# A change to a kernel

A Trainium2 kernel in Tile. Each change is traced through the code before it is run; then its result is given, and at the end why.

## The inputs

From the reference program:

~~~python
D_MODEL = 1024
BATCH = 1
SEQ = 1024
DEPTH = 4
N_MIXERS = 3
EPS = 1e-6
N_GLA = (DEPTH + 2) // 3
N_SGU = (DEPTH + 1) // 3
N_FOX = DEPTH // 3
GLA_HEADS = 4
GLA_DK = D_MODEL // (2 * GLA_HEADS)
GLA_DV = D_MODEL // GLA_HEADS
GLA_KD = GLA_HEADS * GLA_DK
GLA_VD = GLA_HEADS * GLA_DV
GLA_RANK = 16
GLA_NORMALIZER = 16.0
GLA_CHUNK = 64
GLA_IN = 2 * GLA_KD + 2 * GLA_VD + GLA_RANK
SGU_WIDTH = D_MODEL
SGU_GROUPS = 4
SGU_GDIM = SGU_WIDTH // SGU_GROUPS
SGU_CHUNK = 128
SGU_IN = 3 * SGU_WIDTH
FOX_HEADS = 16
FOX_DH = 64
FOX_AD = FOX_HEADS * FOX_DH
FOX_BLOCK = 128
FOX_IN = 4 * FOX_AD + FOX_HEADS
FORGET_BIAS_INIT = 2.0
kernel_name = "hybrid_gla_sgu_fox_trunk"
_drawn_inputs = setup_inputs
def setup_inputs(seed: int = 0) -> dict:
    key = jax.random.key(seed)
    ks = jax.random.split(key, 32)
    D = D_MODEL
    nrm = lambda k, shape, s: jax.random.normal(k, shape, jnp.float32) * s
    return {
        "x": nrm(ks[0], (BATCH, SEQ, D), 1.0),
        "c": nrm(ks[1], (BATCH, D), 1.0),
        "norm_pre_g": 1.0 + nrm(ks[2], (DEPTH, D), 0.1),
        "norm_post_g": 1.0 + nrm(ks[3], (DEPTH, D), 0.1),
        "w_mod": nrm(ks[4], (DEPTH, D, 3 * D), D ** -0.5),
        "b_mod": nrm(ks[5], (DEPTH, 3 * D), 0.01),
        "gla_w_in": nrm(ks[6], (N_GLA, D, GLA_IN), D ** -0.5),
        "gla_w_a2": nrm(ks[7], (N_GLA, GLA_RANK, GLA_KD), GLA_RANK ** -0.5),
        "gla_b_a": nrm(ks[8], (N_GLA, GLA_KD), 0.1),
        "gla_g_head": 1.0 + nrm(ks[9], (N_GLA, GLA_HEADS, GLA_DV), 0.1),
        "gla_w_out": nrm(ks[10], (N_GLA, GLA_VD, D), GLA_VD ** -0.5),
        "sgu_w_in": nrm(ks[11], (N_SGU, D, SGU_IN), D ** -0.5),
        "sgu_ln_g": 1.0 + nrm(ks[12], (N_SGU, SGU_WIDTH), 0.1),
        "sgu_ln_b": nrm(ks[13], (N_SGU, SGU_WIDTH), 0.1),
        "sgu_w_s": nrm(ks[14], (N_SGU, SGU_GROUPS, SGU_CHUNK, SGU_CHUNK), SGU_CHUNK ** -0.5),
        "sgu_b_s": 1.0 + nrm(ks[15], (N_SGU, SGU_GROUPS, SGU_CHUNK), 0.1),
        "sgu_w_out": nrm(ks[16], (N_SGU, SGU_WIDTH, D), SGU_WIDTH ** -0.5),
        "fox_w_in": nrm(ks[17], (N_FOX, D, FOX_IN), D ** -0.5),
        "fox_b_f": FORGET_BIAS_INIT + nrm(ks[18], (N_FOX, FOX_HEADS), 0.1),
        "fox_g_q": 1.0 + nrm(ks[19], (N_FOX, FOX_DH), 0.1),
        "fox_g_k": 1.0 + nrm(ks[20], (N_FOX, FOX_DH), 0.1),
        "fox_w_out": nrm(ks[21], (N_FOX, FOX_AD, D), FOX_AD ** -0.5),
    }
def setup_inputs(seed=0):
    import zlib
    import numpy as np
    out = dict(_drawn_inputs(seed))
    spreads = {}
    factors = {'fox_b_f': 25.896, 'fox_g_q': 2.889, 'fox_g_k': 2.991}
    for name, (base, spread) in spreads.items():
        noise = np.random.default_rng([zlib.crc32(name.encode()), seed]).standard_normal(out[name].shape)
        drawn = base * np.exp(spread * noise) if base else spread * noise
        out[name] = __import__('jax').numpy.asarray(drawn.astype(out[name].dtype))
    for name, factor in factors.items():
        out[name] = (out[name] * factor).astype(out[name].dtype)
    return out
~~~

## The kernel

This version passes the check below. Parts that the changes do not touch are left out, as marked.

~~~python
from contextlib import ExitStack
import concourse.bass as bass
import concourse.tile as tile
from concourse import mybir
from concourse.masks import make_identity
from concourse._compat import with_exitstack
F32 = mybir.dt.float32
F32R = mybir.dt.float32r
U32 = mybir.dt.uint32
AF = mybir.ActivationFunctionType
ALU = mybir.AluOpType
AX = mybir.AxisListType
P = 128
SEQ = 1024
D = 1024
NT = SEQ // P
KT = D // P
EPS = 1e-6
BIG = 1.0e30
GLA_H, GLA_DK, GLA_DV = 4, 128, 256
LEVELS = (64, 32, 16, 8, 4, 2, 1)
FOX_H, FOX_DH = 16, 64
class Trunk:
    def __init__(self, ctx, tc, a, out, layers):
        self.tc, self.nc, self.a, self.out, self.layers = tc, tc.nc, a, out, layers
        PS = bass.MemoryType.PSUM
        pool = lambda name, bufs, **kw: ctx.enter_context(tc.tile_pool(name=name, bufs=bufs, **kw))
# ... lines 28 to 30 left out
        self.sp = pool("sp", 29)
        self.tp = pool("tp", 2)
        self.mp = pool("mp", 4)
        self.pj = pool("pj", 3, space=PS)
        self.pm = pool("pm", 3, space=PS)
        self.pb = pool("pb", 2, space=PS)
        self.dp = pool("dp", 1, space=bass.MemoryType.DRAM)
        self.n = 0
        self.bg = []
        self.wseq, self.wdone, self.wnext = [], [], 0
        self.filler, self.pace, self.due = [], 1, 0
    def nm(self, s):
        self.n += 1
        return f"{s}_{self.n}"
    def s2(self, shape, dt=F32):
        return self.sp.tile([P] + shape, dt, tag="s2", name=self.nm("s2"))
    def s2f(self, shape, dt=F32):
        return self.sp.tile([P] + shape, dt, tag="s2", name=self.nm("s2"))
    def small(self, shape, dt=F32, tag="sm", bufs=None):
        return self.mp.tile([P] + shape, dt, tag=tag, name=self.nm(tag), bufs=bufs)
    def ps(self, tag="pj"):
        p = {"pj": self.pj, "pm": self.pm, "pb": self.pb}[tag]
        return p.tile([P, 512], F32, tag=tag, name=self.nm(tag))
    def setup(self):
        nc, cp, a = self.nc, self.cp, self.a
        self.ident = cp.tile([P, P], F32, name="ident")
        make_identity(nc, self.ident)
        self.ones = cp.tile([P, P], F32, name="ones")
        nc.vector.memset(self.ones, 1.0)
        self.half = cp.tile([P, 8], F32, name="neghalf")
        nc.vector.memset(self.half, -0.5)
        self.junk = cp.tile([P, 256], mybir.dt.bfloat16, name="junk")
        L = a["norm_pre_g"].shape[0]
        rows = cp.tile([P, P], F32, name="rows")
# ... lines 65 to 67 left out
        def put(key, ap, cnt):
            nonlocal n
            nc.sync.dma_start(out=rows[n:n + cnt, 0:ap.shape[1]], in_=ap)
            self.vcol[key] = n
            n += cnt
# ... lines 73 to 84 left out
        pt = self.ps("pm")
        nc.tensor.transpose(pt[:, 0:P], rows, self.ident)
        self.vec = cp.tile([P, P], F32, name="vec")
        nc.vector.tensor_copy(self.vec, pt[:, 0:P])
        c0 = self.vcol["c"]
        th = cp.tile([P, KT], F32, name="cth")
        nc.scalar.activation(th, self.vec[:, c0:c0 + KT], AF.Tanh, scale=0.5)
        nc.vector.scalar_tensor_tensor(th, th, 1.0, self.vec[:, c0:c0 + KT], op0=ALU.add, op1=ALU.mult)
        self.cond = cp.tile([P, KT], F32, name="cond")
        nc.vector.tensor_scalar(self.cond, th, 0.5, None, op0=ALU.mult)
        g0 = self.vcol["ghead"]
        self.ghalf = cp.tile([P, 16], F32, name="ghalf")
        nc.vector.tensor_scalar(self.ghalf, self.vec[:, g0:g0 + 16], 0.5, None, op0=ALU.mult)
        self.lmask = cp.tile([P, len(LEVELS), P], U32, name="lmask")
        self.upper = cp.tile([P, P], F32, name="upper")
# ... lines 100 to 110 left out
        for li in range(len(LEVELS)):
            nc.vector.tensor_tensor(self.lmask[:, li, :], same[li], same[li + 1], op=ALU.subtract)
        self.cmix = [cp.tile([P, 2, P], F32, name=f"cmix{i}") for i in range(2)]
        self.turn = 0
        for t in self.cmix:
            nc.gpsimd.memset(t, 0.0)
        self.hTh = self.hp.tile([P, KT, SEQ], F32R, name="hTh")
        self.hTl = self.hp.tile([P, KT, SEQ], F32R, name="hTl")
        self.xd = [self.dp.tile([SEQ, D], F32, name=f"xd{i}") for i in range(max(1, len(self.layers) - 1))]
        self.yd = [self.dp.tile([SEQ, D], F32, name=f"yd{i}") for i in range(len(self.layers))]
# ... lines 121 to 123 left out
    def mod_pieces(self, l, cols, eng, wide=False):
        nc, a = self.nc, self.a
        if cols[0] < 4:
            self.G[l] = self.cp.tile([P, KT], F32, name=f"G{l}")
            self.SH[l] = self.cp.tile([P, KT], F32, name=f"SH{l}")
        else:
            self.gg[l] = self.cp.tile([P, D], F32, tag="gg", name=f"gg{l}", bufs=1)
        G, SH, gg = self.G[l], self.SH[l], self.gg[l]
        pieces = []
        def col(j):
            st = {}
            def begin():
                acc = self.sp.tile([P, 512], F32, tag="md", name=self.nm("md"), bufs=3)
                nc.gpsimd.memset(acc, 0.0)
                nc.sync.dma_start(out=acc[0:1, :], in_=a["b_mod"][l:l + 1, j * 512:(j + 1) * 512])
                st["acc"] = acc
            def step(kp):
                w = [self.s2([512]) if wide else self.sp.tile([P, 512], F32, tag="md", name=self.nm("md"), bufs=3)
                     for _ in range(2)]
                for i in range(2):
                    kt = 2 * kp + i
                    nc.sync.dma_start(out=w[i], in_=a["w_mod"][l, kt * P:(kt + 1) * P, j * 512:(j + 1) * 512])
                    e = eng[j % len(eng)]
                    e.scalar_tensor_tensor(st["acc"], w[i], self.cond[:, kt:kt + 1], st["acc"],
                                           op0=ALU.mult, op1=ALU.add)
# ... lines 149 to 151 left out
                    pt = self.ps("pm")
# ... lines 153 to 166 left out
                    pt = self.ps("pm")
# ... lines 168 to 174 left out
        return pieces
    def background(self, n):
        for _ in range(min(n, len(self.bg))):
            self.bg.pop(0)()
    def load_w(self, srcs):
        nc = self.nc
        ncol = sum(s.shape[1] for s in srcs)
        parts = []
        for p4 in range(2):
            raw = self.wp.tile([P, 4, ncol], F32, tag="wraw", name=self.nm("wraw"), bufs=2)
# ... lines 185 to 190 left out
            hi = self.wp.tile([P, 4, ncol], F32R, tag="whl", name=self.nm("whi"))
            lo = self.wp.tile([P, 4, ncol], F32R, tag="whl", name=self.nm("wlo"))
# ... lines 193 to 195 left out
        return lambda kt: (parts[kt // 4][0][:, kt % 4, :], parts[kt // 4][1][:, kt % 4, :])
    def plan(self, srcs):
        self.wseq.append(srcs)
    def getw(self):
        while len(self.wdone) < min(self.wnext + 2, len(self.wseq)):
            self.wdone.append(self.load_w(self.wseq[len(self.wdone)]))
        w = self.wdone[self.wnext]
        self.wnext += 1
        return w
    def mm3(self, ps, lh, ll, rh, rl, first, last):
        nc = self.nc
        nc.tensor.matmul(ps, lh, rh, start=first, stop=False)
        nc.tensor.matmul(ps, lh, rl, start=False, stop=False)
        nc.tensor.matmul(ps, ll, rh, start=False, stop=last)
    def proj_tok(self, w, t, ncol, c0=0):
        ps = self.ps("pj")
        ts = slice(t * P, (t + 1) * P)
        for kt in range(KT):
            wh, wl = w(kt)
            self.mm3(ps[:, 0:ncol], self.hTh[:, kt, ts], self.hTl[:, kt, ts],
                     wh[:, c0:c0 + ncol], wl[:, c0:c0 + ncol], kt == 0, kt == KT - 1)
        return ps
    def tick(self):
        self.due += self.pace
        while self.due >= 1:
            self.due -= 1
            self.step()
    def step(self):
        while self.filler and next(self.filler[0], self) is self:
            self.filler.pop(0)
    def drain(self):
        while self.filler:
            self.step()
        self.due = 0
    def fill(self, gen, pace=1):
        self.filler.append(gen)
        self.pace = pace
    def proj_feat(self, w, c0, hf, between=None):
        ps = self.ps("pj")
        ts = slice(hf * 512, (hf + 1) * 512)
        for kt in range(KT):
            wh, wl = w(kt)
            self.mm3(ps, wh[:, c0:c0 + P], wl[:, c0:c0 + P], self.hTh[:, kt, ts], self.hTl[:, kt, ts],
                     kt == 0, kt == KT - 1)
            if between is not None and kt == 3:
                between()
        return ps
    def rsq(self, ss, n, scale, bias=EPS):
        nc = self.nc
        r = self.small([n], tag=f"r{n}")
        nc.gpsimd.tensor_scalar(r, ss, scale, bias, op0=ALU.mult, op1=ALU.add)
        nc.gpsimd.tensor_tensor(r, r, self.half[:, 0:1].to_broadcast([P, n]) if n > 8 else self.half[:, 0:n], op=ALU.pow)
        return r
    def entry_n(self, xt):
        nc = self.nc
        ss = self.small([1], tag="ss1")
        xn = self.tp.tile([P, D], F32, tag="x", name=self.nm("xn"), bufs=4)
        nc.scalar.activation(xn, xt, AF.Square, accum_out=ss)
        r = self.rsq(ss, 1, 1.0 / D)
        nc.vector.tensor_scalar(xn, xt, r, None, op0=ALU.mult)
        return xn
    def entry_a(self, xn):
        nc = self.nc
        pts = []
        for k4 in range(2):
            pt = self.ps("pm")
            for i in range(4):
                kt = k4 * 4 + i
                nc.tensor.transpose(pt[:, i * P:(i + 1) * P], xn[:, kt * P:(kt + 1) * P], self.ident)
            pts.append(pt)
        return pts
    def entry_b(self, l, t, k4, src, h32):
        nc = self.nc
        G, SH = self.G[l], self.SH[l]
        ks, ts = slice(k4 * 4, (k4 + 1) * 4), slice(t * P, (t + 1) * P)
        for i in range(4):
            kt = k4 * 4 + i
            if i < 2:
                nc.vector.tensor_scalar(h32[:, i, :], src[:, i * P:(i + 1) * P], G[:, kt:kt + 1], SH[:, kt:kt + 1],
                                        op0=ALU.mult, op1=ALU.add)
            else:
                nc.scalar.activation(h32[:, i, :], src[:, i * P:(i + 1) * P], AF.Identity, scale=G[:, kt:kt + 1],
                                     bias=SH[:, kt:kt + 1])
        hi = self.hTh[:, ks, ts]
        nc.scalar.copy(hi, h32)
        e = nc.vector if k4 else nc.gpsimd
        e.tensor_tensor(self.hTl[:, ks, ts], h32, hi.bitcast(F32), op=ALU.subtract)
    def entry(self, l, t, xn):
        for k4, pt in enumerate(self.entry_a(xn)):
            self.entry_b(l, t, k4, pt, self.s2([4, P]))
    def plan_out(self, w_out):
        for _ in range(2):
            for cb in range(4):
                self.plan([w_out[:, cb * 256:(cb + 1) * 256]])
    def out_proj(self, li, l, x_src):
        nc = self.nc
        nxt = self.layers[li + 1] if li + 1 < len(self.layers) else None
        for hf in range(2):
            o = [[self.s2([512]) for _ in range(2)] for _ in range(4)]
            ss = [self.small([4], tag="so4", bufs=8) for _ in range(4)]
            for cb in range(4):
                w = self.getw()
                for t in range(4):
                    ps = self.proj_tok(w, hf * 4 + t, 256)
                    with self.tc.high_priority():
                        nc.vector.tensor_tensor(o[t][cb // 2][:, (cb % 2) * 256:(cb % 2) * 256 + 256], ps[:, 0:256],
                                                self.gg[l][:, cb * 256:(cb + 1) * 256], op=ALU.mult)
                        nc.scalar.activation(self.junk, ps[:, 0:256], AF.Square, accum_out=ss[t][:, cb:cb + 1])
                    self.tick()
                self.background(1)
            self.drain()
            self.fill(self.post(li, nxt, hf, o, ss, x_src))
        if nxt is None:
            self.drain()
    def post(self, li, nxt, hf, o, ss, x_src):
        nc = self.nc
        dst = self.out if nxt is None else self.xd[li]
        def load(t):
            xt = self.tp.tile([P, D], F32, tag="x", name=self.nm("x"), bufs=4)
            nc.sync.dma_start(out=xt, in_=x_src[(hf * 4 + t) * P:(hf * 4 + t + 1) * P, :])
            return xt
        def head(t, xt):
            tt = hf * 4 + t
            s1 = self.small([1], tag="ss1")
            nc.vector.reduce_sum(s1, ss[t], axis=AX.X)
            r = self.rsq(s1, 1, 1.0 / D)
            for c in range(2):
                cs = slice(c * 512, (c + 1) * 512)
                nc.vector.scalar_tensor_tensor(xt[:, cs], o[t][c], r, xt[:, cs], op0=ALU.mult, op1=ALU.add)
            nc.sync.dma_start(out=dst[tt * P:(tt + 1) * P, :], in_=xt)
            return None if nxt is None else self.entry_n(xt)
        def tail(t, xn):
            if nxt is not None:
                self.entry(nxt, hf * 4 + t, xn)
        xt = [load(0), load(1)]
        prev = None
        for t in range(4):
            xn = head(t, xt[t])
            if t < 2:
                xt.append(load(t + 2))
            yield
            if prev is not None:
                tail(t - 1, prev)
                yield
            prev = xn
        tail(3, prev)
        yield
    def split_feat(self, li, hf, kept, kts=range(KT)):
        nc = self.nc
        ts = slice(hf * 512, (hf + 1) * 512)
        for kt in kts:
            if kt in kept:
                y = kept[kt][hf]
            else:
                y = self.s2([512])
                nc.sync.dma_start(out=y, in_=self.yd[li][kt * P:(kt + 1) * P, ts])
            nc.scalar.copy(self.hTh[:, kt, ts], y)
            e = nc.vector if kt % 2 else nc.gpsimd
            e.tensor_tensor(self.hTl[:, kt, ts], y, self.hTh[:, kt, ts].bitcast(F32), op=ALU.subtract)
            yield
    def split_tok(self, li, t, kept, yscale):
        nc = self.nc
        ts = slice(t * P, (t + 1) * P)
        ya, yb = self.s2([512]), self.s2([256])
        nc.sync.dma_start(out=ya, in_=self.yd[li][ts, 0:512])
        nc.sync.dma_start(out=yb, in_=self.yd[li][ts, 512:768])
        for k4 in range(2):
            pt = self.ps("pm")
# ... lines 364 to 378 left out
    def gla(self, li, l, x_src):
        nc, a = self.nc, self.a
        j = l // 3
        w_in, w_out = a["gla_w_in"][j], a["gla_w_out"][j]
        QO, KO, VO, ZO, AO = 0, 512, 1024, 2048, 3072
        R = 16
# ... lines 385 to 393 left out
        q, k, v, b, o, r = {}, {}, {}, {}, {}, {}
        def plan_v(h):
            self.plan([w_in[:, VO + h * 256:VO + (h + 1) * 256]] + ([w_in[:, AO:AO + R]] if h == 0 else []))
        def plan_qk(h):
            self.plan([w_in[:, QO + h * P:QO + (h + 1) * P], w_in[:, KO + h * P:KO + (h + 1) * P]])
        def plan_z(h):
            self.plan([w_in[:, ZO + h * 256:ZO + (h + 1) * 256]])
        def do_v(h, w, hf):
            ncol = 256 + R if h == 0 else 256
            if h == 0:
                al = self.small([4, R], tag="al")
            for t in range(hf * 4, hf * 4 + 4):
                ps = self.proj_tok(w, t, ncol)
                if t % 2 == 0:
                    v[h, t // 2] = self.s2([2, 256])
                with self.tc.high_priority():
                    nc.scalar.copy(v[h, t // 2][:, t % 2, :], ps[:, 0:256])
                if h == 0:
                    nc.vector.tensor_copy(al[:, t % 4, :], ps[:, 256:256 + R])
                self.tick()
            if h == 0:
                pt = self.ps("pm")
                for t in range(4):
                    nc.tensor.transpose(pt[0:R, t * P:(t + 1) * P], al[:, t, :], self.ident)
                nc.scalar.copy(alT[hf][0:R], pt[0:R, :])
                nc.vector.tensor_tensor(alT[hf][32:32 + R], pt[0:R, :], alT[hf][0:R].bitcast(F32), op=ALU.subtract)
                nc.scalar.copy(alT[hf][64:64 + R], pt[0:R, :])
        def do_qk(h, w, hf):
            qk = self.tp.tile([P, 2, 512], F32, tag="x", name=self.nm("qk"), bufs=4)
            q[h, hf], k[h, hf] = qk[:, 0, :], qk[:, 1, :]
            ps = self.proj_feat(w, 0, hf, self.tick)
            with self.tc.high_priority():
                nc.scalar.activation(q[h, hf], ps, AF.Copy, scale=GLA_DK ** -0.5)
            self.tick()
            ps = self.proj_feat(w, P, hf, self.tick)
            with self.tc.high_priority():
                nc.vector.tensor_copy(k[h, hf], ps)
            self.tick()
# ... lines 432 to 435 left out
                ps = self.ps("pm")
# ... lines 437 to 449 left out
        IS = 1.0 / 16.0
        yscale = self.ghalf[:, j * 8:j * 8 + 8]
        state = {}
        def mix(h, hf):
# ... lines 454 to 487 left out
            lps = {}
            def scores(n, et):
                if n % 2 == 0:
                    lps[0] = self.ps("pb").rearrange("p (l i t) -> p l i t", l=2, t=P)
                lp = lps[0]
                for i in range(2):
                    nc.tensor.matmul(lp[:, n % 2, i, :], et[:, i * P:(i + 1) * P], et[:, (i + 2) * P:(i + 3) * P],
                                     start=True, stop=True)
                for i in range(2):
                    nc.vector.copy_predicated(cm[:, i, :], self.lmask[:, n, :], lp[:, n % 2, i, :])
            ets = {}
            LAG = 3
# ... lines 500 to 503 left out
                    pa = self.ps("pm")
# ... lines 505 to 509 left out
                    pt = self.ps("pm")
# ... lines 511 to 520 left out
            pt = self.ps("pm")
# ... lines 522 to 527 left out
            for c in range(4):
# ... lines 529 to 531 left out
                if cg < NT - 1:
                    pu = self.ps("pm")
                    nc.tensor.matmul(pu[:, 0:256], keT[:, c, :], vt, start=True, stop=True)
                    sn = self.tp.tile([P, 256], F32, tag="st", name=self.nm("st"), bufs=2)
# ... lines 536 to 540 left out
                po = self.ps("pm")
# ... lines 542 to 569 left out
        order = [("v", 1), ("qk", 1), ("v", 2), ("qk", 2), ("z", 0), ("v", 3), ("qk", 3), ("z", 1), ("z", 2), ("z", 3)]
        plan_v(0)
        plan_qk(0)
        for kind, h in order:
            {"v": plan_v, "qk": plan_qk, "z": plan_z}[kind](h)
        self.plan_out(w_out)
        def steps():
            for h in range(GLA_H):
                for hf in range(2):
                    yield from mix(h, hf)
        wv, wq = self.getw(), self.getw()
        for hf in range(2):
# ... lines 582 to 586 left out
        for kind, h in order:
# ... lines 588 to 601 left out
    def sgu(self, li, l, x_src):
        nc, a = self.nc, self.a
        j = l // 3
        w_in, w_out = a["sgu_w_in"][j], a["sgu_w_out"][j]
        v = [[None, None] for _ in range(NT)]
        st = [self.small([2, 6], tag="bn", bufs=NT) for _ in range(NT)]
        def do_v(g, w, t):
            ps = self.proj_tok(w, t, 256)
            if g % 2 == 0:
                v[t][g // 2] = self.s2([512])
            nc.scalar.activation(v[t][g // 2][:, (g % 2) * 256:(g % 2) * 256 + 256], ps[:, 0:256], AF.Gelu_apprx_tanh)
            if g % 2 == 1:
                nc.vector.bn_stats(st[t][:, g // 2, :], v[t][g // 2])
            self.tick()
        def norm(t):
            mv = self.small([2], tag="mv")
            nc.vector.bn_aggr(mv, st[t])
            r = self.rsq(mv[:, 1:2], 1, 1.0)
            for c in range(2):
                nc.vector.tensor_scalar(v[t][c], v[t][c], mv[:, 0:1], r, op0=ALU.subtract, op1=ALU.mult)
                nc.gpsimd.tensor_tensor(v[t][c], v[t][c], lg[c], op=ALU.mult)
                nc.gpsimd.tensor_tensor(v[t][c], v[t][c], lb[c], op=ALU.add)
# ... lines 624 to 631 left out
        for hf in range(2):
# ... lines 633 to 641 left out
        pt = self.ps("pm")
# ... lines 643 to 660 left out
        for g in range(4):
# ... lines 662 to 672 left out
                    pm = self.ps("pb")
# ... lines 674 to 681 left out
            if g == 3:
                kept = {6: y[0], 7: y[1]}
                self.fill(self.split_feat(li, 0, kept), 4)
            self.zgate(li, self.getw(), g, y, g == 3)
            self.background(2)
        self.drain()
        self.fill(self.split_feat(li, 1, kept), 1)
        self.out_proj(li, l, x_src)
    def zgate(self, li, w, g, y, keep):
        nc = self.nc
        for hf in range(2):
            for fb in range(2):
                ps = self.proj_feat(w, fb * P, hf)
                th = self.s2([512])
                with self.tc.high_priority():
                    self.silu2(th, ps)
                yt = y[fb][hf]
                nc.vector.scalar_tensor_tensor(yt, yt, 0.5, th, op0=ALU.mult, op1=ALU.mult)
                if not keep:
                    f0 = g * 256 + fb * P
                    nc.sync.dma_start(out=self.yd[li][f0:f0 + P, hf * 512:(hf + 1) * 512], in_=yt)
                elif hf:
                    self.tick()
    def fox(self, li, l, x_src):
        nc, a = self.nc, self.a
        j = l // 3
        w_in, w_out = a["fox_w_in"][j], a["fox_w_out"][j]
        AD = FOX_H * FOX_DH
        nfd = self.dp.tile([FOX_H, SEQ], F32, name=f"nf{l}")
        nfT = [self.s2([512])[0:FOX_H] for _ in range(2)]
        mneg = self.cp.tile([P, P], F32, name=f"mneg{l}")
        nc.gpsimd.memset(mneg, 0.0)
        nc.gpsimd.affine_select(out=mneg, in_=mneg, pattern=[[-1, P]], compare_op=ALU.is_ge, fill=-BIG,
                                base=0, channel_multiplier=1)
        gq = self.small([1], tag="gq", bufs=1)
        nc.vector.tensor_scalar(gq, self.vec[:, self.vcol["gq"]:self.vcol["gq"] + 1], FOX_DH ** -0.5, None, op0=ALU.mult)
        gk = self.vec[:, self.vcol["gk"]:self.vcol["gk"] + 1]
        bf = self.vec[0:FOX_H, self.vcol["bf"]:self.vcol["bf"] + 1]
        def forget(hf, al):
            pt = self.ps("pm")
            for t in range(4):
                nc.tensor.transpose(pt[0:FOX_H, t * P:(t + 1) * P], al[:, t, :], self.ident)
            f = pt[0:FOX_H, :]
            t1, mn = self.s2([512])[0:FOX_H], self.s2([512])[0:FOX_H]
            nc.scalar.activation(t1, f, AF.Abs, bias=bf)
            nc.vector.tensor_scalar(mn, f, bf, 0.0, op0=ALU.add, op1=ALU.min)
            nc.scalar.activation(t1, t1, AF.Exp, scale=-1.0)
            nc.scalar.activation(t1, t1, AF.Ln, bias=1.0)
            nc.vector.tensor_tensor(t1, t1, mn, op=ALU.subtract)
            for c in range(4):
                c0 = c * P
                init = nfT[hf][:, c0 - 1:c0] if c else (nfT[0][:, 511:512] if hf else 0.0)
                nc.vector.tensor_tensor_scan(nfT[hf][:, c0:c0 + P], self.ones[0:FOX_H], t1[:, c0:c0 + P], init,
                                             op0=ALU.mult, op1=ALU.add)
            nc.sync.dma_start(out=nfd[:, hf * 512:(hf + 1) * 512], in_=nfT[hf])
        def raw(w, hf, ncol=256, al=None):
            r = []
            for t in range(hf * 4, hf * 4 + 4):
                ps = self.proj_tok(w, t, ncol)
                if t % 2 == 0:
                    r.append(self.s2([2, 256]))
                with self.tc.high_priority():
                    nc.scalar.copy(r[-1][:, t % 2, :], ps[:, 0:256])
                if al is not None:
                    nc.vector.tensor_copy(al[:, t % 4, :], ps[:, 256:272])
                self.tick()
            return r
        def do_v(g, w, hf):
            al = self.small([4, 16], tag="al") if g == 0 else None
            r = raw(w, hf, 272 if g == 0 else 256, al)
            if g == 0:
                forget(hf, al)
            return r
        def do_qk(w, hf):
            r = raw(w, hf)
            ss = self.small([4, 4], tag="ssq")
            for i in range(2):
                sq = self.s2([2, 256])
                nc.gpsimd.tensor_tensor(sq, r[i], r[i], op=ALU.mult)
                nc.vector.reduce_sum(ss[:, 2 * i:2 * i + 2, :], sq.rearrange("p i (h d) -> p i h d", d=FOX_DH), axis=AX.X)
            rs = self.rsq(ss.rearrange("p t h -> p (t h)"), 16, 1.0 / FOX_DH).rearrange("p (t h) -> p t h", h=4)
            for i in range(2):
                rv = r[i].rearrange("p i (h d) -> p i h d", d=FOX_DH)
                nc.vector.tensor_tensor(rv, rv, rs[:, 2 * i:2 * i + 2, :].unsqueeze(3).to_broadcast([P, 2, 4, FOX_DH]),
                                        op=ALU.mult)
            return r
        own, oth = (slice(0, 64), slice(64, P)), (slice(64, P), slice(0, 64))
        def flip(src, c0, hf, scale):
            pt = self.ps("pm")
            for t in range(4):
                nc.tensor.transpose(pt[:, t * P:(t + 1) * P], src[hf * 2 + t // 2][:, t % 2, c0:c0 + P], self.ident)
            hi = [self.s2([512], F32R) for _ in range(2)]
            for i in range(2):
                nc.scalar.activation(hi[i][own[i]], pt[own[i]], AF.Copy, scale=scale[own[i]])
            return pt, hi
        def flip_q(src, hf):
            pt, hi = flip(src, 0, hf, gq)
            lo = self.s2([512], F32R)
            for i in range(2):
                nc.vector.scalar_tensor_tensor(lo[own[i]], pt[own[i]], gq[own[i]], hi[i][own[i]].bitcast(F32),
                                               op0=ALU.mult, op1=ALU.subtract)
                nc.vector.tensor_copy(hi[i][oth[i]], hi[i][own[i]].bitcast(F32))
            return hi + [lo]
        def flip_k(src, hf):
            pt, hi = flip(src, P, hf, gk)
            for i in range(2):
                nc.vector.scalar_tensor_tensor(hi[i][oth[i]], pt[own[i]], gk[own[i]], hi[i][own[i]].bitcast(F32),
                                               op0=ALU.mult, op1=ALU.subtract)
            return hi
        def attn(pr, qk, v, y):
            ks, nf = [], []
            vc = (pr % 2) * P
            for hb in range(2):
                nh = []
                for c in range(2):
                    n1 = self.s2([512])
                    nc.sync.dma_start(out=n1, in_=nfd[2 * pr + hb:2 * pr + hb + 1, c * 512:(c + 1) * 512].partition_broadcast(P))
                    nh.append(n1)
                nf.append(nh)
            for ib in range(NT):
                if ib % 4 == 0:
                    ks.append(flip_k(qk, ib // 4))
                    qs = flip_q(qk, ib // 4)
                n = ib * P
                qc = slice((ib % 4) * P, (ib % 4 + 1) * P)
                pts = []
                for hb in range(2):
                    p = self.tp.tile([P, D], F32, tag="x", name=self.nm("p"), bufs=4)
                    m = self.small([3], tag="mx")
                    db = self.small([P], tag="db")
                    nc.gpsimd.tensor_tensor(db, nf[hb][ib // 4][:, qc], mneg, op=ALU.add)
                    nm = 0
                    for c in range((n + P + 511) // 512):
                        w = min(512, n + P - c * 512)
                        sp = self.ps("pb")
                        nc.tensor.matmul(sp[:, 0:w], qs[hb][:, qc], ks[c][hb][:, 0:w], start=True, stop=False)
                        nc.tensor.matmul(sp[:, 0:w], qs[2][own[hb], qc], ks[c][hb][own[hb], 0:w], start=False, stop=True)
                        d0 = w if c * 512 + w < n + P else w - P
                        if d0 > 0:
                            nc.vector.tensor_tensor_reduce(p[:, c * 512:c * 512 + d0], sp[:, 0:d0], nf[hb][c][:, 0:d0],
                                                           op0=ALU.add, op1=ALU.max, scale=1.0, scalar=-3.0e38,
                                                           accum_out=m[:, nm:nm + 1])
                            nm += 1
                        if d0 < w:
                            nc.vector.tensor_tensor_reduce(p[:, n:n + P], sp[:, d0:w], db, op0=ALU.add, op1=ALU.max,
                                                           scale=1.0, scalar=-3.0e38, accum_out=m[:, nm:nm + 1])
                            nm += 1
                    ng = self.small([1], tag="ng")
                    nc.vector.tensor_reduce(ng, m[:, 0:nm], axis=AX.X, op=ALU.max, negate=True)
                    ls = self.small([2], tag="ls")
                    nc.scalar.activation(p[:, 0:n + P], p[:, 0:n + P], AF.Exp, bias=ng, accum_out=ls[:, 0:1])
                    nc.vector.reciprocal(ls[:, 1:2], ls[:, 0:1])
                    nc.gpsimd.tensor_scalar(p[:, 0:n + P], p[:, 0:n + P], ls[:, 1:2], 0.0, op0=ALU.mult, op1=ALU.add)
                    ph = []
                    for c in range((n + P + 511) // 512):
                        nb = min(4, ib + 1 - c * 4)
                        pt = self.ps("pm")
                        for b in range(nb):
                            nc.tensor.transpose(pt[:, b * P:(b + 1) * P], p[:, (c * 4 + b) * P:(c * 4 + b + 1) * P], self.ident)
                        ptt = self.s2([512])
                        if c == 0 or hb == 0:
                            nc.scalar.copy(ptt[:, 0:nb * P], pt[:, 0:nb * P])
                        else:
                            nc.vector.tensor_copy(ptt[:, 0:nb * P], pt[:, 0:nb * P])
                        ph.append(ptt)
                    pts.append(ph)
                po = self.ps("pm")
                for jb in range(ib + 1):
                    for hb in range(2):
                        nc.tensor.matmul(po[own[hb], 0:P], v[jb // 2][:, jb % 2, vc + hb * 64:vc + hb * 64 + 64],
                                         pts[hb][jb // 4][:, (jb % 4) * P:(jb % 4 + 1) * P], start=jb == 0, stop=jb == ib)
                nc.vector.tensor_copy(y[ib // 4][:, qc], po[:, 0:P])
        def plan_v(g):
            self.plan([w_in[:, 2 * AD + g * 256:2 * AD + (g + 1) * 256]] + ([w_in[:, 4 * AD:4 * AD + 16]] if g == 0 else []))
        def plan_qk(p):
            self.plan([w_in[:, p * P:(p + 1) * P], w_in[:, AD + p * P:AD + (p + 1) * P]])
        def plan_z(g):
            self.plan([w_in[:, 3 * AD + g * 256:3 * AD + (g + 1) * 256]])
        NP = FOX_H // 2
        plan_v(0)
        plan_qk(0)
        for p in range(NP):
            if p + 1 < NP:
                if p % 2:
                    plan_v((p + 1) // 2)
                plan_qk(p + 1)
            if p % 2:
                plan_z(p // 2)
        self.plan_out(w_out)
        wv, wq = self.getw(), self.getw()
        v, qk = [], []
        for hf in range(2):
            v += do_v(0, wv, hf)
            qk += do_qk(wq, hf)
            self.drain()
        for p in range(NP):
            if p % 2 == 0:
                y = {0: [self.s2([512]) for _ in range(2)], 1: [self.s2([512]) for _ in range(2)]}
            if p + 1 < NP:
                if p % 2:
                    w = self.getw()
                    v2 = do_v((p + 1) // 2, w, 0) + do_v((p + 1) // 2, w, 1)
                w = self.getw()
                qk2 = do_qk(w, 0) + do_qk(w, 1)
                self.background(3)
            attn(p, qk, v, y[p % 2])
            if p % 2:
                self.zgate(li, self.getw(), p // 2, y, p == NP - 1)
                v = v2
            qk = qk2
        kept = {6: y[0], 7: y[1]}
        self.fill(self.split_feat(li, 0, kept))
        self.drain()
        self.fill(self.split_feat(li, 1, kept))
        self.out_proj(li, l, x_src)
    def silu2(self, dst, ps):
        nc = self.nc
        nc.scalar.activation(dst, ps, AF.Tanh, scale=0.5)
        nc.vector.scalar_tensor_tensor(dst, dst, 1.0, ps, op0=ALU.add, op1=ALU.mult)
    def run(self):
        nc = self.nc
        self.setup()
        x = self.a["x"][0]
        l0 = self.layers[0]
        xts, raw = {}, []
        def load_x(t):
            xts[t] = self.tp.tile([P, D], F32, tag="x", name=self.nm("x"), bufs=4)
            nc.sync.dma_start(out=xts[t], in_=x[t * P:(t + 1) * P, :])
        def first(t):
            row = []
            for pt in self.entry_a(self.entry_n(xts[t])):
                r = self.s2([4, P])
                nc.scalar.copy(r.rearrange("p k t -> p (k t)"), pt)
                row.append(r)
            raw.append(row)
        for t in range(3):
            load_x(t)
        for pc in self.mod_pieces(l0, (0, 2, 1, 3), [nc.vector], True):
            pc()
        for t in range(NT):
            if t >= 3:
                load_x(t)
            first(t)
            for k4 in range(2):
                r = raw[t][k4]
                self.entry_b(l0, t, k4, r.rearrange("p k t -> p (k t)"), r)
        src = x
        for li, l in enumerate(self.layers):
            self.bg += self.mod_pieces(l, range(4, 6), [nc.vector])
            if li + 1 < len(self.layers):
                self.bg += self.mod_pieces(self.layers[li + 1], range(4), [nc.vector])
            getattr(self, ("gla", "sgu", "fox")[l % 3])(li, l, src)
            if li < len(self.xd):
                src = self.xd[li]
@with_exitstack
def trunk(ctx, tc, a, out, layers=(0, 1, 2, 3)):
    Trunk(ctx, tc, a, out, layers).run()
_INS = ["x", "c", "norm_pre_g", "norm_post_g", "w_mod", "b_mod", "gla_w_in", "gla_w_a2", "gla_b_a", "gla_g_head",
        "gla_w_out", "sgu_w_in", "sgu_ln_g", "sgu_ln_b", "sgu_w_s", "sgu_b_s", "sgu_w_out", "fox_w_in", "fox_b_f",
        "fox_g_q", "fox_g_k", "fox_w_out"]
def kernel(**inputs):
    import numpy as _np
    import concourse.bacc as _bacc
    from concourse.bass_utils import run_bass_kernel_spmd as _run
    nc = _bacc.Bacc("TRN2", target_bir_lowering=False, num_devices=1)
    arrays, a = {}, {}
    for name in _INS:
        v = _np.ascontiguousarray(inputs[name])
        arrays[f"in_{name}"] = v
        a[name] = nc.dram_tensor(f"in_{name}", v.shape, mybir.dt.from_np(v.dtype), kind="ExternalInput").ap()
    out = nc.dram_tensor("out_0", (1, SEQ, D), F32, kind="ExternalOutput").ap()
# ... lines 953 to 957 left out
~~~

## The check

Each version is built for the chip and then run in the instruction-level simulator with its race detector on. The run must end, and the outputs must be finite and agree with the reference within bounds. A version can fail by a data race, a semaphore race, a deadlock, NaN or inf, wrong values, a read of memory that it has not written, or a refusal by the build. The simulator fills memory that was never written with NaN and refuses most reads of bytes that still belong to an earlier tile. Tile gives a tile its slot at its first write; tiles of one tag take their slots in the order in which the code first writes them, while other ready work may be reordered; a deadlock over slots is found when the kernel is built.

## Change 1, to the kernel above

~~~diff
--- before.py
+++ after.py
@@ -304,6 +304,7 @@
                     self.tick()
                 self.background(1)
             self.drain()
+            self.background(len(self.bg))
             self.fill(self.post(li, nxt, hf, o, ss, x_src))
         if nxt is None:
             self.drain()
@@ -734,26 +735,29 @@
                 nc.vector.tensor_tensor_scan(nfT[hf][:, c0:c0 + P], self.ones[0:FOX_H], t1[:, c0:c0 + P], init,
                                              op0=ALU.mult, op1=ALU.add)
             nc.sync.dma_start(out=nfd[:, hf * 512:(hf + 1) * 512], in_=nfT[hf])
-        def raw(w, hf, ncol=256, al=None):
-            r = []
-            for t in range(hf * 4, hf * 4 + 4):
-                ps = self.proj_tok(w, t, ncol)
-                if t % 2 == 0:
-                    r.append(self.s2([2, 256]))
-                with self.tc.high_priority():
-                    nc.scalar.copy(r[-1][:, t % 2, :], ps[:, 0:256])
-                if al is not None:
-                    nc.vector.tensor_copy(al[:, t % 4, :], ps[:, 256:272])
-                self.tick()
-            return r
         def do_v(g, w, hf):
             al = self.small([4, 16], tag="al") if g == 0 else None
-            r = raw(w, hf, 272 if g == 0 else 256, al)
+            for pb in range(2):
+                v[2 * g + pb, hf] = self.s2([4, P])
+            for t in range(4):
+                ps = self.proj_tok(w, hf * 4 + t, 272 if g == 0 else 256)
+                with self.tc.high_priority():
+                    nc.scalar.copy(v[2 * g, hf][:, t, :], ps[:, 0:P])
+                    nc.vector.tensor_copy(v[2 * g + 1, hf][:, t, :], ps[:, P:256])
+                if g == 0:
+                    nc.vector.tensor_copy(al[:, t, :], ps[:, 256:272])
+                self.tick()
             if g == 0:
                 forget(hf, al)
-            return r
-        def do_qk(w, hf):
-            r = raw(w, hf)
+        def do_qk(p, w, hf):
+            r = qk[p, hf] = [None, None]
+            for t in range(4):
+                ps = self.proj_tok(w, hf * 4 + t, 256)
+                if t % 2 == 0:
+                    r[t // 2] = self.s2([2, 256])
+                with self.tc.high_priority():
+                    nc.scalar.copy(r[t // 2][:, t % 2, :], ps[:, 0:256])
+                self.tick()
             ss = self.small([4, 4], tag="ssq")
             for i in range(2):
                 sq = self.s2([2, 256])
@@ -764,134 +768,155 @@
                 rv = r[i].rearrange("p i (h d) -> p i h d", d=FOX_DH)
                 nc.vector.tensor_tensor(rv, rv, rs[:, 2 * i:2 * i + 2, :].unsqueeze(3).to_broadcast([P, 2, 4, FOX_DH]),
                                         op=ALU.mult)
-            return r
+        def do_z(p, w):
+            for hf in range(2):
+                ps = self.proj_feat(w, 0, hf, self.tick)
+                y[p, hf] = self.s2([512])
+                with self.tc.high_priority():
+                    self.silu2(y[p, hf], ps)
+                self.tick()
         own, oth = (slice(0, 64), slice(64, P)), (slice(64, P), slice(0, 64))
-        def flip(src, c0, hf, scale):
+        def flip(src, c0, scale):
             pt = self.ps("pm")
             for t in range(4):
-                nc.tensor.transpose(pt[:, t * P:(t + 1) * P], src[hf * 2 + t // 2][:, t % 2, c0:c0 + P], self.ident)
+                nc.tensor.transpose(pt[:, t * P:(t + 1) * P], src[t // 2][:, t % 2, c0:c0 + P], self.ident)
             hi = [self.s2([512], F32R) for _ in range(2)]
             for i in range(2):
                 nc.scalar.activation(hi[i][own[i]], pt[own[i]], AF.Copy, scale=scale[own[i]])
             return pt, hi
-        def flip_q(src, hf):
-            pt, hi = flip(src, 0, hf, gq)
+        def flip_q(src):
+            pt, hi = flip(src, 0, gq)
             lo = self.s2([512], F32R)
             for i in range(2):
                 nc.vector.scalar_tensor_tensor(lo[own[i]], pt[own[i]], gq[own[i]], hi[i][own[i]].bitcast(F32),
                                                op0=ALU.mult, op1=ALU.subtract)
                 nc.vector.tensor_copy(hi[i][oth[i]], hi[i][own[i]].bitcast(F32))
             return hi + [lo]
-        def flip_k(src, hf):
-            pt, hi = flip(src, P, hf, gk)
+        def flip_k(src):
+            pt, hi = flip(src, P, gk)
             for i in range(2):
                 nc.vector.scalar_tensor_tensor(hi[i][oth[i]], pt[own[i]], gk[own[i]], hi[i][own[i]].bitcast(F32),
                                                op0=ALU.mult, op1=ALU.subtract)
             return hi
-        def attn(pr, qk, v, y):
-            ks, nf = [], []
-            vc = (pr % 2) * P
+        ks, qs, nf = {}, {}, {}
+        def prep(p, hf):
             for hb in range(2):
-                nh = []
-                for c in range(2):
-                    n1 = self.s2([512])
-                    nc.sync.dma_start(out=n1, in_=nfd[2 * pr + hb:2 * pr + hb + 1, c * 512:(c + 1) * 512].partition_broadcast(P))
-                    nh.append(n1)
-                nf.append(nh)
-            for ib in range(NT):
-                if ib % 4 == 0:
-                    ks.append(flip_k(qk, ib // 4))
-                    qs = flip_q(qk, ib // 4)
-                n = ib * P
-                qc = slice((ib % 4) * P, (ib % 4 + 1) * P)
-                pts = []
+                nf[p, hf, hb] = self.s2([512])
+                nc.sync.dma_start(out=nf[p, hf, hb],
+                                  in_=nfd[2 * p + hb:2 * p + hb + 1, hf * 512:(hf + 1) * 512].partition_broadcast(P))
+            ks[p, hf] = flip_k(qk[p, hf])
+            qs[p, hf] = flip_q(qk[p, hf])
+        def weigh(p, ib, hb):
+            n = ib * P
+            qc = slice((ib % 4) * P, (ib % 4 + 1) * P)
+            q3 = qs[p, ib // 4]
+            e = self.tp.tile([P, D], F32, tag="x", name=self.nm("p"), bufs=4)
+            m = self.small([3], tag="mx")
+            db = self.small([P], tag="db")
+            nc.gpsimd.tensor_tensor(db, nf[p, ib // 4, hb][:, qc], mneg, op=ALU.add)
+            nm = 0
+            for c in range((n + P + 511) // 512):
+                w = min(512, n + P - c * 512)
+                k2 = ks[p, c][hb]
+                sp = self.ps("pb")
+                nc.tensor.matmul(sp[:, 0:w], q3[hb][:, qc], k2[:, 0:w], start=True, stop=False)
+                nc.tensor.matmul(sp[:, 0:w], q3[2][own[hb], qc], k2[own[hb], 0:w], start=False, stop=True)
+                d0 = w if c * 512 + w < n + P else w - P
+                if d0 > 0:
+                    nc.vector.tensor_tensor_reduce(e[:, c * 512:c * 512 + d0], sp[:, 0:d0], nf[p, c, hb][:, 0:d0],
+                                                   op0=ALU.add, op1=ALU.max, scale=1.0, scalar=-3.0e38,
+                                                   accum_out=m[:, nm:nm + 1])
+                    nm += 1
+                if d0 < w:
+                    nc.vector.tensor_tensor_reduce(e[:, n:n + P], sp[:, d0:w], db, op0=ALU.add, op1=ALU.max,
+                                                   scale=1.0, scalar=-3.0e38, accum_out=m[:, nm:nm + 1])
+                    nm += 1
+            ng = self.small([1], tag="ng")
+            nc.vector.tensor_reduce(ng, m[:, 0:nm], axis=AX.X, op=ALU.max, negate=True)
+            ls = self.small([2], tag="ls")
+            nc.scalar.activation(e[:, 0:n + P], e[:, 0:n + P], AF.Exp, bias=ng, accum_out=ls[:, 0:1])
+            nc.vector.reciprocal(ls[:, 1:2], ls[:, 0:1])
+            nc.gpsimd.tensor_scalar(e[:, 0:n + P], e[:, 0:n + P], ls[:, 1:2], 0.0, op0=ALU.mult, op1=ALU.add)
+            return e
+        def turn(ib, hb, e):
+            r = []
+            for c in range(ib // 4 + 1):
+                nb = min(4, ib + 1 - c * 4)
+                pt = self.ps("pm")
+                for i in range(nb):
+                    nc.tensor.transpose(pt[:, i * P:(i + 1) * P], e[:, (c * 4 + i) * P:(c * 4 + i + 1) * P], self.ident)
+                et = self.s2([512])
+                if c == 0 or hb == 0:
+                    nc.scalar.copy(et[:, 0:nb * P], pt[:, 0:nb * P])
+                else:
+                    nc.vector.tensor_copy(et[:, 0:nb * P], pt[:, 0:nb * P])
+                r.append(et)
+            return r
+        def apply(p, ib, pts):
+            hf, qc = ib // 4, slice((ib % 4) * P, (ib % 4 + 1) * P)
+            po = self.ps("pm")
+            for jb in range(ib + 1):
                 for hb in range(2):
-                    p = self.tp.tile([P, D], F32, tag="x", name=self.nm("p"), bufs=4)
-                    m = self.small([3], tag="mx")
-                    db = self.small([P], tag="db")
-                    nc.gpsimd.tensor_tensor(db, nf[hb][ib // 4][:, qc], mneg, op=ALU.add)
-                    nm = 0
-                    for c in range((n + P + 511) // 512):
-                        w = min(512, n + P - c * 512)
-                        sp = self.ps("pb")
-                        nc.tensor.matmul(sp[:, 0:w], qs[hb][:, qc], ks[c][hb][:, 0:w], start=True, stop=False)
-                        nc.tensor.matmul(sp[:, 0:w], qs[2][own[hb], qc], ks[c][hb][own[hb], 0:w], start=False, stop=True)
-                        d0 = w if c * 512 + w < n + P else w - P
-                        if d0 > 0:
-                            nc.vector.tensor_tensor_reduce(p[:, c * 512:c * 512 + d0], sp[:, 0:d0], nf[hb][c][:, 0:d0],
-                                                           op0=ALU.add, op1=ALU.max, scale=1.0, scalar=-3.0e38,
-                                                           accum_out=m[:, nm:nm + 1])
-                            nm += 1
-                        if d0 < w:
-                            nc.vector.tensor_tensor_reduce(p[:, n:n + P], sp[:, d0:w], db, op0=ALU.add, op1=ALU.max,
-                                                           scale=1.0, scalar=-3.0e38, accum_out=m[:, nm:nm + 1])
-                            nm += 1
-                    ng = self.small([1], tag="ng")
-                    nc.vector.tensor_reduce(ng, m[:, 0:nm], axis=AX.X, op=ALU.max, negate=True)
-                    ls = self.small([2], tag="ls")
-                    nc.scalar.activation(p[:, 0:n + P], p[:, 0:n + P], AF.Exp, bias=ng, accum_out=ls[:, 0:1])
-                    nc.vector.reciprocal(ls[:, 1:2], ls[:, 0:1])
-                    nc.gpsimd.tensor_scalar(p[:, 0:n + P], p[:, 0:n + P], ls[:, 1:2], 0.0, op0=ALU.mult, op1=ALU.add)
-                    ph = []
-                    for c in range((n + P + 511) // 512):
-                        nb = min(4, ib + 1 - c * 4)
-                        pt = self.ps("pm")
-                        for b in range(nb):
-                            nc.tensor.transpose(pt[:, b * P:(b + 1) * P], p[:, (c * 4 + b) * P:(c * 4 + b + 1) * P], self.ident)
-                        ptt = self.s2([512])
-                        if c == 0 or hb == 0:
-                            nc.scalar.copy(ptt[:, 0:nb * P], pt[:, 0:nb * P])
-                        else:
-                            nc.vector.tensor_copy(ptt[:, 0:nb * P], pt[:, 0:nb * P])
-                        ph.append(ptt)
-                    pts.append(ph)
-                po = self.ps("pm")
-                for jb in range(ib + 1):
-                    for hb in range(2):
-                        nc.tensor.matmul(po[own[hb], 0:P], v[jb // 2][:, jb % 2, vc + hb * 64:vc + hb * 64 + 64],
-                                         pts[hb][jb // 4][:, (jb % 4) * P:(jb % 4 + 1) * P], start=jb == 0, stop=jb == ib)
-                nc.vector.tensor_copy(y[ib // 4][:, qc], po[:, 0:P])
-        def plan_v(g):
-            self.plan([w_in[:, 2 * AD + g * 256:2 * AD + (g + 1) * 256]] + ([w_in[:, 4 * AD:4 * AD + 16]] if g == 0 else []))
-        def plan_qk(p):
-            self.plan([w_in[:, p * P:(p + 1) * P], w_in[:, AD + p * P:AD + (p + 1) * P]])
-        def plan_z(g):
-            self.plan([w_in[:, 3 * AD + g * 256:3 * AD + (g + 1) * 256]])
+                    nc.tensor.matmul(po[own[hb], 0:P], v[p, jb // 4][:, jb % 4, hb * 64:hb * 64 + 64],
+                                     pts[hb][jb // 4][:, (jb % 4) * P:(jb % 4 + 1) * P], start=jb == 0, stop=jb == ib)
+            yt = y[p, hf]
+            nc.vector.scalar_tensor_tensor(yt[:, qc], po[:, 0:P], 0.5, yt[:, qc], op0=ALU.mult, op1=ALU.mult)
+            if ib % 4 == 3 and p < NP - 1:
+                nc.sync.dma_start(out=self.yd[li][p * P:(p + 1) * P, hf * 512:(hf + 1) * 512], in_=yt)
+        def steps(units):
+            es, pts = {}, {}
+            for n in range(len(units) + LAG):
+                if n < len(units):
+                    p, ib, hb = units[n]
+                    if hb == 0 and ib % 4 == 0:
+                        prep(p, ib // 4)
+                    es[n] = weigh(p, ib, hb)
+                if n >= LAG:
+                    p, ib, hb = units[n - LAG]
+                    pts[hb] = turn(ib, hb, es.pop(n - LAG))
+                    if hb:
+                        apply(p, ib, pts)
+                yield
+        LAG = 2
         NP = FOX_H // 2
-        plan_v(0)
-        plan_qk(0)
-        for p in range(NP):
-            if p + 1 < NP:
-                if p % 2:
-                    plan_v((p + 1) // 2)
-                plan_qk(p + 1)
-            if p % 2:
-                plan_z(p // 2)
+        block = lambda c0, n: w_in[:, c0:c0 + n]
+        plans = {"v": lambda g: [block(2 * AD + g * 256, 256)] + ([block(4 * AD, 16)] if g == 0 else []),
+                 "qk": lambda p: [block(p * P, P), block(AD + p * P, P)],
+                 "z": lambda p: [block(3 * AD + p * P, P)]}
+        order = [("z", 0)]
+        for p in range(1, NP):
+            if p % 2 == 0:
+                order.append(("v", p // 2))
+            order += [("qk", p), ("z", p)]
+        for kind, i in [("v", 0), ("qk", 0)] + order:
+            self.plan(plans[kind](i))
         self.plan_out(w_out)
+        v, qk, y = {}, {}, {}
         wv, wq = self.getw(), self.getw()
-        v, qk = [], []
         for hf in range(2):
-            v += do_v(0, wv, hf)
-            qk += do_qk(wq, hf)
+            do_v(0, wv, hf)
+            do_qk(0, wq, hf)
             self.drain()
-        for p in range(NP):
-            if p % 2 == 0:
-                y = {0: [self.s2([512]) for _ in range(2)], 1: [self.s2([512]) for _ in range(2)]}
-            if p + 1 < NP:
-                if p % 2:
-                    w = self.getw()
-                    v2 = do_v((p + 1) // 2, w, 0) + do_v((p + 1) // 2, w, 1)
-                w = self.getw()
-                qk2 = do_qk(w, 0) + do_qk(w, 1)
-                self.background(3)
-            attn(p, qk, v, y[p % 2])
-            if p % 2:
-                self.zgate(li, self.getw(), p // 2, y, p == NP - 1)
-                v = v2
-            qk = qk2
-        kept = {6: y[0], 7: y[1]}
-        self.fill(self.split_feat(li, 0, kept))
+        units = [(p, ib, hb) for p in range(NP) for ib in range(NT) for hb in range(2)]
+        cut = len(units) - NT
+        for kind, i in order:
+            w = self.getw()
+            if kind == "z":
+                do_z(i, w)
+                if i == 0:
+                    self.fill(steps(units[:cut]), 16 / 12 - 1e-6)
+            else:
+                if kind == "v" or i % 2:
+                    self.pace = (0.8 if kind == "v" else 16 / 12) - 1e-6
+                for hf in range(2):
+                    (do_v if kind == "v" else do_qk)(i, w, hf)
+            self.background(2)
+        kept = {KT - 1: [y[NP - 1, 0], y[NP - 1, 1]]}
+        self.fill(self.split_feat(li, 0, kept, range(KT - 1)))
         self.drain()
+        for _ in self.split_feat(li, 0, kept, (KT - 1,)):
+            pass
+        self.fill(steps(units[cut:]), 1.4)
         self.fill(self.split_feat(li, 1, kept))
         self.out_proj(li, l, x_src)
     def silu2(self, dst, ps):
~~~

### Trace

1. The hunks in order.
 - `out_proj`: `self.background(len(self.bg))` after `self.drain()`. It touches the remaining `bg` pieces (tag `md`, PSUM `pm`).
 - `raw` is removed. `do_v` writes `v[pair, hf]` as `[4, P]` s2 tiles, and `do_qk` writes `qk[p, hf]` as two `[2, 256]` s2 tiles.
 - `do_z` is new: `y[p, hf]` holds the gate, written by `silu2` from a `pj` bank, and weights are 128 columns wide.
 - `flip*` lose the `hf` index. `attn` becomes `prep`, `weigh`, `turn`, `apply` and the generator `steps` (tags s2, x, mx, db, ng, ls; banks `pb`, `pm`).
 - The driver has a new weight order, paces 0.8 and 16/12, the split at `cut`, and `kept` with key 7 only.

2. Flush of `bg`. Could it overwrite something still needed? `gg` has one slot, but `bg` holds only this layer's `gg` pieces and the next layer's `G`/`SH` pieces; a later `gg` is queued only in `run` at the next layer. The flush stands before `self.fill(self.post(...))`, so `G[nxt]` is emitted no later than before. In fox, 18 calls of `background(2)` now precede `out_proj`, against seven of `background(3)` earlier: up to 36 pieces against up to 21. Lines inside `col` are left out; the emission order of the pieces is unchanged. Nothing suspicious remains here.

3. Weight order. Plans are v0, qk0, z0, qk1, z1, v1, qk2, z2, qk3, z3, and so on, then `plan_out`. The driver calls `getw` twice and then once per element of `order`, the same list. z is `block(3 * AD + p * P, P)`, 128 columns, and `proj_feat(w, 0, hf)` reads columns 0:128. `load_w` takes `ncol` as the sum of widths, and 128 is below the existing 272; lines 185–190 and 193–195 are left out. Sequence and widths agree.

4. Does a step ever reach a name not yet emitted? Before the fill, `drain` sets `due` to 0, and `do_z(0)` makes 4 ticks at the earlier pace 1 with an empty filler, leaving 0. Then qk1 and z1 give 8+4 = 12 ticks at 4/3−1e-6: 15.99999, so 15 steps (units 0 to 14). Phase 2 has 20 ticks at 0.8: 16 more. Each phase p ends with 16p−1 steps done, and `prep(p, 0)` is step 16p, so pair p starts only in phase p+1. By then `qk[p]`, `v[p]` and `y[p]` exist. Last: phase 7 ends at 111 steps, and the drain emits 111 to 121. No early name and no KeyError.

5. `cut` = 128−8 = 120. Units 112 to 119 are p=7, ib 0..3; units 120 to 127 are ib 4..7. `steps(units[:120])` runs 122 trips, so the LAG of 2 empties and `y[7, 0]` is complete. `split_feat(li, 0, kept, range(KT - 1))` is behind it in the filler and reads `yd` rows of pairs 0..6, stored by `apply` at `ib % 4 == 3`. Then kt 7 comes from `y[7, 0]`. The second generator begins with (7, 4, 0), which calls `prep(7, 1)`, while `ks[7, 0]` and `nf[7, 0, hb]` stay in the dicts. The hf 1 split is queued behind it. `out_proj` for hf 0 reads only tokens 0..511 of hTh; 10+8 steps against 16 ticks, and `drain` empties the other 2 before hf 1. The order closes.

6. Slots of s2: 29. Since first writes follow code order, the question is whether live tiles in emission order exceed 29. The worst candidate is an even phase, taken as phase 2 with pair 1 in `steps`.
 Cumulative steps at tick t are floor(15.99998 + 0.8t). `prep(1, 1)` is step 24, reached at tick 12, the end of qk2 hf 0.
 Live there: v[1] 2, v[2] and v[3] 4, qk[1,1] 2, qk[2,0] 2, y[1] 2, nf 4, ks 4 = 20. The transposes of `flip_q` are emitted before its `hi` is written, so qk[1,1] leaves: 18+3 = 21. One tile from `turn` makes 22.

7. Further in phase 2. At tick 16, step 27: v 6, qk[2] 4, y[1,1] 1 (y[1,0] is stored at step 25), nf 4, ks 4, qs 3 = 22, and `turn` of unit 25 completes four transposed tiles: 26. At tick 18, step 29, y[2,0] is added: 23+4 = 27. At step 30 the hb 0 copies (2 nf, 2 ks, 1 qs) have had their last weigh. At the next phase's first tick, unit 31's weigh precedes `turn` of unit 29, so nf, ks and qs of pair 1 are gone before the next `prep`. The peak of 27 fits 29. The temporary `sq` stands at 23.

8. Other places for s2. An odd phase has v 4 in place of 6, so it is lower. In `out_proj` hf 0: v 2, y[7,1] 1, nf 4, ks 4, qs 3, transposed 4, plus four o tiles up to tick 8: 22; after step 7 the nf, ks and qs leave before the second four o tiles matter. In phase 0: o of the earlier post 8, h32, v 4, qk 4, nfT 2, t1, mn and sq stay well under 29.

9. Other slots. Tag x, 4 slots: at step n the tiles of n, n−1 and n−2 live, 3 in all. `post` loads come only after the steps end. `mx`, `db`, `ng`, `ls` are consumed inside one `weigh`. PSUM: one `pj` during the `between` tick, one `pm` at a time for flip, turn and po, one `pb`: 3+3+2 suffice.

10. A tick inside `proj_feat` at `kt == 3` places other matmuls amid an open accumulation. Does a start flag clear it? The Trainium skill says a first matmul clears the bank holding its own output on the quadrants written; the inserted ones write `pm` and `pb` tiles, which are different banks from `pj`. Within `po`, hb 0 is on partitions 0–63 and hb 1 on 64–127, separate quadrants, so each start is private.

11. Values. `v[p, jb // 4][:, jb % 4, hb * 64:...]`: token block jb sits at half jb//4, slot jb%4; columns 0:P and P:256 go to pairs 2g and 2g+1. `turn` uses `ib // 4 + 1` chunks, equal to (n+P+511)//512 at ib 3 (1) and ib 4 (2). `silu2` leaves (tanh(z/2)+1)·z, which is 2·silu; `apply` multiplies by po and 0.5. Feature rows p·128 match hb·64 rows of po and the z block. The old product is preserved.

12. Operands. `apply` has one PSUM input and one SBUF input on VectorE, inside the limit of one PSUM tensor input that the Trainium skill gives; both start at partition 0, and the output equals `in1` exactly. `do_v` reads the same bank from ScalarE and VectorE; the PSUM collision rule would bite if unsynchronised, but Tile serialises same-bank accesses of two engines within a tensor.

13. DRAM. `nfd` halves are written in phase 0's `forget` and read by `prep` from phase 1 on, through a tracked tile. `yd` likewise.

14. Weighing. No certain fault was found. The riskiest new access is the s2 population in even phases, closed by `if hb == 0 and ib % 4 == 0: prep(...)` together with the paces, which hold it near 27 of 29. The remaining risk lies in left-out `load_w` lines with 128 columns. The forecast is that the version passes.

Verdict before the run: it passes the check (chance of passing: 84 in 100).

### Result

The version passed the check.

## Why change 1 passed

A near version read memory that it had not written, or went out of bounds:

~~~text
RuntimeError: Attempt to read data for sbuf tensor G3_9449 (id: 974) accessed memory that's uninitialized
~~~

From that version to this one:

~~~diff
--- before.py
+++ after.py
@@ -305,4 +305,5 @@
                 self.background(1)
             self.drain()
+            self.background(len(self.bg))
             self.fill(self.post(li, nxt, hf, o, ss, x_src))
         if nxt is None:
@@ -910,5 +911,5 @@
                 for hf in range(2):
                     (do_v if kind == "v" else do_qk)(i, w, hf)
-            self.background(1)
+            self.background(2)
         kept = {KT - 1: [y[NP - 1, 0], y[NP - 1, 1]]}
         self.fill(self.split_feat(li, 0, kept, range(KT - 1)))
~~~

The weak place is the background queue. `run` queues layer 3's `G`/`SH` pieces in `self.bg` behind fox's own `gg` pieces, and `post` reads them through `tail`, `entry` and `entry_b`. `tail(0)` comes in the generator's third step, so at the third tick of the second half of `out_proj`, before that half's first `background(1)`.

Pieces offered before the fill:
- Earlier kernel: seven calls of `background(3)` plus four of `background(1)`, 25.
- Near version: `order` has 18 elements, so 18 + 4 = 22.
- This version: 36 + 4 = 40, and `self.background(len(self.bg))` then empties the queue whatever its length.

The near version's message, uninitialized `G3`, fits a read of `G` emitted before its remaining pieces. Its two differing lines both deal with that. Which one alone would suffice is not run, and the piece count rests on left-out lines of `col` and `mod_pieces`. The deciding rule comes from the code and the message: a tile's writers must be emitted before its readers, since Tile orders only accesses in the sequence it is given.

The s2 slots also hold: with the printed paces the recounted peak is 27 of 29.

On a chip. No chip run of this version is shown, and a pass in the simulator leaves that open.

The trace in hindsight. The forecast was right. Step 2 decided it: it put the flush before `self.fill(self.post(...))` and counted up to 36 against up to 21 pieces correctly. It did not go on to find that the flush guards the first `entry_b` of layer 3, and step 14 named the s2 population as the riskiest access instead; the near version shows that the queue was the weak place. The slot counts in steps 6 to 8 and the step counts in step 4 recount as written. The pass settles the s2 doubt and the doubt about 128-column weights through the left-out `load_w` lines. Steps 2 and 3 rested partly on left-out lines.

To carry over. When a rewrite changes how often a background queue is popped, count the pops emitted before the first reader of what the queue produces, or find a line that empties the queue before that reader.
